# A change to a kernel

A Trainium2 kernel in Tile. Each change is traced through the code before it is run; then its result is given, and at the end why.

## The inputs

From the reference program:

~~~python
D_MODEL = 1024
BATCH = 1
SEQ = 512
DEPTH = 2
D_FF = 2816
PLE_DIM = 256
CONV_WIDTH = 3
CONV_CH = 512
S5_CH = 512
S5_GROUP = 16
S5_GROUPS = S5_CH // S5_GROUP
S5_STATE = 64
AB_IN = 3 * CONV_CH + S5_CH
N_HEADS = 8
HEAD_DIM = 128
N_KV_HEADS = 2
IDX_HEADS = 8
IDX_DIM = 64
TOPK_MAX = 256
Q_BLOCK = 128
C_SIZES = (N_HEADS * HEAD_DIM, N_KV_HEADS * HEAD_DIM, N_KV_HEADS * HEAD_DIM,
           IDX_HEADS * IDX_DIM, IDX_DIM, IDX_HEADS)
C_SPLITS = tuple(int(v) for v in np.cumsum(C_SIZES)[:-1])
C_IN = int(sum(C_SIZES))
ROPE_THETA = 500000.0
ROT_FRAC = 4
LN_EPS = 1e-5
DN_ALPHA = (2 * DEPTH) ** 0.25
DN_BETA = (8 * DEPTH) ** -0.25
N_EVEN = (DEPTH + 1) // 2
N_ODD = DEPTH // 2
kernel_name = 'hybrid_conv_s5_dsa_macaron_deepnorm'
~~~

The reference program's inputs, by name, type and shape:

~~~text
x: float32 [1, 512, 1024]
p: float32 [2, 1, 512, 256]
positions: int32 [1, 512]
ln_g: float32 [2, 3, 1024]
ln_b: float32 [2, 3, 1024]
ffn_w1: float32 [2, 2, 1024, 2816]
ffn_w3: float32 [2, 2, 1024, 2816]
ffn_w2: float32 [2, 2, 2816, 1024]
ple_w_proj: float32 [2, 256, 1024]
ple_w_gate: float32 [2, 1024, 1024]
ab_w_in: float32 [1, 1024, 2048]
ab_w_out: float32 [1, 1024, 1024]
conv_w: float32 [1, 3, 512]
s5_lam_re: float32 [1, 32, 64]
s5_lam_im: float32 [1, 32, 64]
s5_log_dt: float32 [1, 32]
s5_b_re: float32 [1, 32, 64, 16]
s5_b_im: float32 [1, 32, 64, 16]
s5_c_re: float32 [1, 32, 16, 64]
s5_c_im: float32 [1, 32, 16, 64]
s5_d: float32 [1, 512]
s5_w_glu: float32 [1, 512, 512]
s5_b_glu: float32 [1, 512]
c_w_in: float32 [1, 1024, 2120]
c_w_out: float32 [1, 1024, 1024]
~~~

## The kernel

This version passes the check below. Parts that the changes do not touch are left out, as marked.

~~~python
import math
from contextlib import ExitStack
import numpy as np
import concourse.bass as bass
import concourse.tile as tile
from concourse import mybir
from concourse._compat import with_exitstack
F = mybir.dt.float32
R = mybir.dt.float32r
I32 = mybir.dt.int32
AF = mybir.ActivationFunctionType
OP = mybir.AluOpType
P = 128
T = 512
HALF = T // 2
D = 1024
KD = D // P
FF = 2816
NF = FF // P
ALPHA = math.sqrt(2.0)
# ... lines 21 to 27 stand in the diff
FAR = -1.0e30
TOPK = 128
WI_SCALE = 8 ** -0.5 * 64 ** -0.5
QK_SCALE = P ** -0.5
def short_parts(x, n):
    out = []
    for _ in range(n):
        m, e = math.frexp(x)
        part = math.ldexp(math.floor(m * 256), e - 8)
        out.append(part)
        x -= part
# ... lines 39 to 49 stand in the diff
    def _load(self):
        i = self.loaded
        src = self.pieces[i]
        w = src.shape[-1]
        t = self.raw_pool.tile([P, WIDE], F, name="wraw", tag="wraw")
        self.nc.sync.dma_start(t[:, :w], src)
        self.raw[i] = (t, w)
        self.loaded += 1
    def _split(self):
# ... lines 59 to 61 left out
        t, w = self.raw.pop(i)
        hi = self.pool.tile([P, WIDE], R, name="whi", tag="whi")
        lo = self.pool.tile([P, WIDE], R, name="wlo", tag="wlo")
        self.nc.scalar.copy(hi[:, :w], t[:, :w])
        self.lo_engine.tensor_sub(lo[:, :w], t[:, :w], hi[:, :w].bitcast(F))
        self.got[i] = (hi, lo)
        self.split += 1
    def ahead(self):
        while self.loaded < min(self.n, self.freed + self.LOAD):
            self._load()
        while self.split < min(self.n, self.freed + self.SPLIT):
            self._split()
    def take(self):
        i = self.used
        while self.split <= i:
            self._split()
        self.used += 1
        return self.got.pop(i)
    def free(self, n=1):
        for _ in range(n):
            self.freed += 1
            self.ahead()
class Norm:
    def __init__(self, p, ln, h):
        self.p, self.ln, self.h = p, ln, h
        self.fwd, self.bk = {}, {}
        self.st = p.work.tile([P, 2, 2, 6], F, name="lnst")
    def banks(self, q):
        if q not in self.fwd:
            tag = "L" if q == 0 else ("U" if self.h == 0 else "D")
            self.fwd[q] = [self.p.bank(tag) for _ in range(2)]
        return self.fwd[q]
    def transposes(self, js):
        p = self.p
        for q in range(2):
            for j in js:
                t0 = self.h * HALF + q * P
                b = self.banks(q)[j // 4]
                p.nc.tensor.transpose(b[:, (j % 4) * P:(j % 4 + 1) * P], p.u[:, j, t0:t0 + P], p.ident)
# ... lines 101 to 111 stand in the diff
        v.tensor_scalar(y.bitcast(I32), y.bitcast(I32), -1.0, float(0x5F3759DF), op0=OP.mult, op1=OP.add)
        v.tensor_scalar(n, n, -0.5, None, op0=OP.mult)
        for _ in range(3):
            v.tensor_mul(z, y, y)
            v.tensor_mul(z, z, n)
            v.scalar_tensor_tensor(y, z, 1.5, y, op0=OP.add, op1=OP.mult)
        v.scalar_tensor_tensor(m, mv[:, :, 0], -1.0, y, op0=OP.mult, op1=OP.mult)
        self.y, self.m = y, m
        self.tn = [p.work.tile([P, D], F, name="tn", tag="t4") for _ in range(2)]
    def scale(self, c):
        nc = self.p.nc
        for q in range(2):
            o, i = self.tn[q][:, c * T:(c + 1) * T], self.banks(q)[c]
            y, m = self.y[:, q:q + 1], self.m[:, q:q + 1]
            if q == 0:
                nc.scalar.activation(o, i, AF.Identity, bias=m, scale=y)
            else:
# ... lines 129 to 135 stand in the diff
                p.nc.tensor.transpose(b[:, s * HALF + q * P:s * HALF + (q + 1) * P],
                                      self.tn[q][:, (2 * jp + s) * P:(2 * jp + s + 1) * P], p.ident)
    def out(self, jp):
        p, nc = self.p, self.p.nc
        cols = slice(self.h * HALF, (self.h + 1) * HALF)
        xh, xl = p.x
        for s in range(2):
# ... lines 143 to 170 stand in the diff
    def __init__(self, ctx, tc, a):
        self.ctx, self.tc, self.nc, self.a = ctx, tc, tc.nc, a
        nc = self.nc
        ctx.enter_context(tc.manual_schedule())
        self.keep = ctx.enter_context(tc.tile_pool(name="keep", bufs=1))
        self.work = ctx.enter_context(tc.tile_pool(name="work", bufs=2))
# ... lines 177 to 187 stand in the diff
        self.lnw = self.keep.tile([P, 6, 2, KD], F, name="lnw")
        self.bgs = None
        self.pending = None
    def bank(self, tag):
        return self.psum.tile([P, T], F, name=tag, tag=tag, bufs={"U": 4, "D": 2, "L": 2}[tag])
    def pair(self):
        return tuple(self.pairs.tile([P, KD, T], R, name=f"x{s}", tag=f"x{s}") for s in "hl")
    def bg(self, n=1):
        for _ in range(n):
            if self.bgs is not None and next(self.bgs, self) is self:
                self.bgs = None
    def bg_all(self):
        while self.bgs is not None:
            self.bg()
    def mm(self, out, w, x, ks, xs, cols, first=True, last=True):
        (wh, wl), (xh, xl) = w, x
        n = len(ks)
        for i, (k, xk) in enumerate(zip(ks, xs)):
            s = slice(k * P, (k + 1) * P)
            for j, (p, q) in enumerate(((wh, xh), (wh, xl), (wl, xh))):
# ... lines 208 to 213 stand in the diff
        self.mm(b, w, self.x, range(KD), range(KD), slice(0, T))
        self.ws.free()
        return b
    def group(self, done):
        ws = self.ws
        w = [ws.take() for _ in range(4)]
        p = [self.bank("U") for _ in range(4)]
        for h in range(2):
            cols = slice(h * HALF, (h + 1) * HALF)
            for m in range(0, 4, 2):
                for k in range(KD):
                    for q in (m, m + 1):
# ... lines 226 to 234 stand in the diff
        p = [self.bank("U") for _ in range(4)]
        for k in range(KD):
            for q in range(4):
                self.mm(p[q], w[q], self.x, [k], [k], slice(0, T), k == 0, k == KD - 1)
        for m in range(0, 4, 2):
            ws.free(2)
            done(m, p[m:m + 2])
    def split_pair(self, pair, j, src, lo=None):
        nc = self.nc
        hi, low = pair
        nc.scalar.copy(hi[:, j, :], src)
        (lo or nc.gpsimd).tensor_sub(low[:, j, :], src, hi[:, j, :].bitcast(F))
    def begin(self):
        nc, ws = self.nc, self.ws
        self.x = self.pair()
        ws._load()
        for k in range(KD):
            nc.sync.dma_start(self.u[:, k, :], self.a["x"][:, k, :])
            if k in (1, 3, 5):
                ws._load()
        nc.scalar.dma_start(self.lnw, self.a["lnw"])
        io = self.work.tile([P, P], I32, name="io", tag="t4")
        nc.gpsimd.iota(io, pattern=[[1, P]], base=0, channel_multiplier=-1)
        nc.vector.tensor_scalar(self.ident, io, 0.0, None, op0=OP.is_equal)
        ws._split()
        for k in range(KD):
            self.split_pair(self.x, k, self.u[:, k, :], nc.vector if k % 3 else nc.gpsimd)
            if k in (1, 3, 5):
                ws._split()
    def gate(self, pa, pb, g, i):
        nc = self.nc
        t = self.work.tile([P, 2, T], F, name="gt", tag="t4")
        nc.scalar.activation(t[:, 0], pa, AF.Silu)
        nc.vector.scalar_tensor_tensor(t[:, 1], t[:, 0], 0.5, pb, op0=OP.mult, op1=OP.mult)
        self.split_pair(g, i, t[:, 1])
    def ffn(self, ln, bg=0):
        ws = self.ws
        for c, (f0, f1) in enumerate(CHUNKS):
            g = self.pair()
            f = f0
            if c == 0:
                run = self.group if self.pending else self.group_whole
                run(lambda m, b: self.gate(b[0], b[1], g, m // 2))
                self.pending = None
# ... lines 279 to 287 left out
            if c < len(CHUNKS) - 1:
                for j in range(KD):
                    self.down(ws.take(), 0, g, range(n), j, c == 0)
                    ws.free()
                    self.bg(bg)
            else:
                self.bg_all()
                n -= TAIL
                per = KD // n
                for j in range(KD):
                    if j % per == 0:
                        w = ws.take()
                    self.down(w, (j % per) * n, g, range(n), j, False)
                    if j % per == per - 1:
                        ws.free()
                self.tail(g, n, ln)
    def down(self, w, k0, g, fs, j, first):
        d = self.bank("D")
        self.mm(d, w, g, range(k0, k0 + len(fs)), fs, slice(0, T))
        self.add_u(self.u[:, j, :], d, first)
    def add_u(self, u, d, first):
        if first:
            self.nc.vector.scalar_tensor_tensor(u, u, ALPHA, d, op0=OP.mult, op1=OP.add)
        else:
            self.nc.vector.tensor_add(u, u, d)
# ... lines 313 to 318 stand in the diff
            if h == 1:
                self.x = self.pair()
            for jp in range(4):
                d = self.bank("D")
                for s in range(2):
                    o = d[:, s * HALF:(s + 1) * HALF]
# ... lines 325 to 330 stand in the diff
                self.add_u(uu, d.rearrange("p (s t) -> p s t", s=2), False)
                if jp:
# ... lines 333 to 338 stand in the diff
        n, r, e = (pool.tile(shape, F, name=f"ex{s}", tag=f"e{s}") for s in "nre")
        c = pool.tile(shape, F, name="exc", tag="ec")
        v.tensor_scalar(c, x, -150.0, 100.0, op0=OP.max, op1=OP.min)
        v.tensor_scalar(n, c, 1.4426950408889634, ROUND, op0=OP.mult, op1=OP.add)
        yield
        v.tensor_scalar(n, n, ROUND, None, op0=OP.subtract)
        v.scalar_tensor_tensor(r, n, -0.693359375, c, op0=OP.mult, op1=OP.add)
        yield
        v.scalar_tensor_tensor(r, n, 2.12194440e-4, r, op0=OP.mult, op1=OP.add)
        v.tensor_scalar(n, n, -127.0, 128.0, op0=OP.max, op1=OP.min)
        yield
        v.tensor_scalar(n.bitcast(I32), n, 127.0, 8388608.0, op0=OP.add, op1=OP.mult)
        v.tensor_scalar(e, r, 1 / 5040, None, op0=OP.mult)
        yield
        for k in (720, 120, 24, 6, 2, 1):
            v.scalar_tensor_tensor(e, e, 1.0 / k, r, op0=OP.add, op1=OP.mult)
            yield
        v.scalar_tensor_tensor(out, e, 1.0, n, op0=OP.add, op1=OP.mult)
        yield
    def sin_cos(self, pool, sin, cos, x, shape):
        v = self.nc.vector
        n, r, q, s = (pool.tile(shape, F, name=f"sc{s}", tag=f"e{s}") for s in "nrec")
        src = x
        for big in (8192.0, 1.0):
            v.tensor_scalar(n, src, 1 / (math.pi * big), ROUND, op0=OP.mult, op1=OP.add)
# ... lines 364 to 366 left out
            for part in PI_PARTS:
                v.scalar_tensor_tensor(r, n, -part * big, src, op0=OP.mult, op1=OP.add)
                src = r
                yield
        v.tensor_scalar(s, n, 0.5, -0.25, op0=OP.mult, op1=OP.add)
        yield
        v.tensor_scalar(s, s, ROUND, ROUND, op0=OP.add, op1=OP.subtract)
        yield
        v.scalar_tensor_tensor(n, s, -2.0, n, op0=OP.mult, op1=OP.add)
        yield
        v.tensor_scalar(n, n, -2.0, 1.0, op0=OP.mult, op1=OP.add)
# ... lines 378 to 381 left out
        for out, k0 in ((sin, 15), (cos, 14)):
            v.tensor_scalar(out, q, (-1) ** (k0 // 2) / f(k0), None, op0=OP.mult)
            yield
            for k in range(k0 - 2, 1, -2):
                v.scalar_tensor_tensor(out, out, (-1) ** (k // 2) / f(k), q, op0=OP.add, op1=OP.mult)
                yield
        v.scalar_tensor_tensor(sin, sin, 1.0, r, op0=OP.add, op1=OP.mult)
# ... lines 389 to 391 left out
        v.scalar_tensor_tensor(cos, cos, 1.0, n, op0=OP.add, op1=OP.mult)
        yield
    def cmul(self, pool, out, a, b, shape, tag):
        v = self.nc.vector
        t = pool.tile(shape, F, name="cm", tag=tag)
# ... lines 397 to 401 left out
        t = pool.tile(shape, F, name="cm", tag=tag)
# ... lines 403 to 407 left out
    def s5_setup(self, es):
        nc, a = self.nc, self.a
        v = nc.vector
        pool = es.enter_context(self.tc.tile_pool(name="s5set", bufs=1))
        S = [P, 16]
        big = [pool.tile([P, 4096], F, name=f"big{i}", tag=f"big{i}") for i in range(2)]
# ... lines 414 to 418 left out
        t = {k: pool.tile(S, F, name=f"s5{k}") for k in
             ("dt", "mag", "th", "sn", "cs", "ar", "ai", "den", "fr", "fi", "x", "nr")}
# ... lines 421 to 428 left out
        yield from self.sin_cos(pool, t["sn"], t["cs"], t["th"], S)
        v.tensor_mul(t["ar"], t["mag"], t["cs"])
# ... lines 431 to 436 left out
        v.reciprocal(t["den"], t["den"])
        v.tensor_scalar(t["nr"], t["ar"], -1.0, None, op0=OP.add)
        yield
        for out, p, q, op in (("fr", "nr", "ai", OP.add), ("fi", "ai", "nr", OP.subtract)):
# ... lines 441 to 450 left out
        pt = [big[0][:, i * 2048:(i + 1) * 2048].rearrange("p (i k) -> p i k", k=P) for i in range(2)]
        tmp = big[1]
        e = [[pool.tile(S, F, name=f"e{i}{s}") for s in "ri"] for i in range(2)]
        def square(out, x):
# ... lines 455 to 457 left out
            v.scalar_tensor_tensor(out[1], x[0], 2.0, x[1], op0=OP.mult, op1=OP.mult)
        square(e[0], (t["cs"], t["sn"]))
# ... lines 460 to 462 left out
        v.memset(pt[0][:, :, 0:1], 1.0)
        v.memset(pt[1][:, :, 0:1], 0.0)
        cur, m = 1, 1
        while m < P:
            er, ei = (x[:, :, None].to_broadcast([P, 16, m]) for x in e[cur])
            lo = [x[:, :, 0:m] for x in pt]
            up = [x[:, :, m:2 * m] for x in pt]
# ... lines 470 to 487 left out
        packs = self.s5d = [self.dram.tile([P, 3584], F, name=f"s5d{i}") for i in range(4)]
        for f in range(4):
            for i in range(2):
                nc.gpsimd.dma_start(packs[f][:, i * 512:(i + 1) * 512].rearrange("p (q k) -> p q k", k=P),
                                    pt[i][:, 4 * f:4 * f + 4, :])
            yield
        C = [P, 16, 16]
# ... lines 495 to 504 stand in the diff
                rows = slice(64 * half, 64 * half + 64)
                o = dst[rows, :, 16 * half:16 * half + 16]
                if sign is None:
                    v.tensor_copy(o, src[rows])
# ... lines 509 to 532 stand in the diff
        cc = [[pool.tile(C, F, name=f"bb{i}{s}") for s in "ri"] for i in range(2)]
        c0 = [pool.tile([P, 16, 32], F, name=f"c0{s}") for s in "ri"]
        for s in range(2):
            nc.gpsimd.memset(c0[s], 0.0)
            v.tensor_copy(cc[0][s], bc[:, 2 + s])
            yield
        diagonal(c0[0], cc[0][0])
        yield
        diagonal(c0[1], cc[0][1], -1.0)
        yield
        for d in range(4):
            yield from self.cmul(pool, cc[1 - d % 2], ca, cc[d % 2], C, "cm")
            diagonal(CB[:, 0, :, d, :], cc[1 - d % 2][0])
            yield
            diagonal(CB[:, 1, :, d, :], cc[1 - d % 2][1], -1.0)
            yield
        yield
        for f in range(4):
            for r in range(2):
                nc.gpsimd.dma_start(packs[f][:, 2048 + r * 512:2048 + (r + 1) * 512],
                                    CB[:, r, 4 * f:4 * f + 4].rearrange("p i t c -> p (i t c)"))
        KB = big[0][:, :2048].rearrange("p (f d c) -> p f d c", f=4, d=4)
        nc.gpsimd.memset(KB, 0.0)
        yield
        pk = self.bank("L")
        for i in range(16):
# ... lines 559 to 568 stand in the diff
        for q in range(4):
            rows = slice(32 * q, 32 * q + 32)
            nc.scalar.copy(KB[rows, :, :, 32 * q:32 * q + 32],
                           pk[rows].rearrange("p (f d c) -> p f d c", f=4, d=4))
            yield
        for f in range(4):
            nc.gpsimd.dma_start(packs[f][:, 3072:3584], KB[:, f].rearrange("p d c -> p (d c)"))
        yield
    def mixer_ab(self, ln):
        nc, ws, a = self.nc, self.ws, self.a
        v = nc.vector
        es = ExitStack()
        pool = es.enter_context(self.tc.tile_pool(name="ab", bufs=1))
        small = pool.tile([P, 20], F, name="small")
# ... lines 583 to 588 stand in the diff
        def load(f):
            packs[f] = pool.tile([P, 3584], F, name="pack", tag="pack", bufs=2)
            nc.sync.dma_start(packs[f], self.s5d[f])
        load(0)
        load(1)
# ... lines 594 to 625 stand in the diff
                    v.tensor_tensor_scan(x, self.s5r[:, 4 * f + q:4 * f + q + 1].to_broadcast([P, P]), x, 0.0,
                                         op0=OP.mult, op1=OP.add)
            h = pool.tile([P, 2, 4, P + 2], F, name="hz", tag="hz", bufs=2)
            hz[f] = h
            nc.gpsimd.memset(h[:, :, :, 0:1], 0.0)
            t1 = self.work.tile([P, 2, T], F, name="m1", tag="t4")
            t2 = self.work.tile([P, 2, T], F, name="m2", tag="t4")
            v.tensor_mul(t1[:, 0], zz[:, 0], c)
            nc.gpsimd.tensor_mul(t1[:, 1], zz[:, 1], s)
            nc.gpsimd.tensor_mul(t2[:, 0], zz[:, 0], s)
            v.tensor_mul(t2[:, 1], zz[:, 1], c)
            t1, t2 = (t.rearrange("p r (q k) -> p r q k", q=4) for t in (t1, t2))
            v.tensor_sub(h[:, 0, :, 1:P + 1], t1[:, 0], t1[:, 1])
            nc.gpsimd.tensor_add(h[:, 1, :, 1:P + 1], t2[:, 0], t2[:, 1])
        def output(f):
# ... lines 641 to 647 stand in the diff
                                 start=d == 0, stop=False, skip_group_check=True)
            h = hz.pop(f)
            for t in range(4):
                for r in range(2):
                    for q in range(4):
# ... lines 653 to 659 stand in the diff
            self.split_pair(Y, 4 + f, z[:, f])
            if f + 2 < 4:
                load(f + 2)
        conv = {}
        def hc(ct):
            b = self.whole()
            conv[ct] = pool.tile([P, T], F, name="hc")
            nc.scalar.copy(conv[ct], b)
        def gc(ct):
            b = self.whole()
            uu = pool.tile([P, T + 2], F, name="uu")
            vv = pool.tile([P, T], F, name="vv")
            nc.gpsimd.memset(uu[:, 0:2], 0.0)
            v.tensor_mul(uu[:, 2:], conv[ct], b)
            conv[ct] = vv
            v.tensor_scalar(vv, uu[:, 0:T], cw[:, ct, 0:1], None, op0=OP.mult)
            for j in (1, 2):
                v.scalar_tensor_tensor(vv, uu[:, j:j + T], cw[:, ct, j:j + 1], vv, op0=OP.mult, op1=OP.add)
        def gb(ct):
            b = self.whole()
            vv = conv.pop(ct)
# ... lines 681 to 688 left out
        for i in range(2):
            w = ws.take()
            for s in range(2):
                b = self.bank("U")
                self.mm(b, w, Y, range(4 * s, 4 * s + 4), range(4, 8), slice(0, T))
                banks.append(b)
            ws.free()
        for f in range(4):
            t = self.work.tile([P, 2, T], F, name="gl", tag="t4")
            nc.scalar.activation(t[:, 0], banks[f], AF.Sigmoid, bias=bglu[:, f:f + 1])
            v.tensor_mul(t[:, 1], t[:, 0], z[:, f])
            self.split_pair(Y, 4 + f, t[:, 1])
        for j in range(KD):
            if j % 2 == 0:
                w = ws.take()
            self.down(w, (j % 2) * 4, Y, range(4), j, True)
            if j % 2:
                ws.free()
        self.tail(Y, 4, ln)
        es.close()
    def rope_setup(self, pool):
# ... lines 710 to 721 left out
        for i in range(2):
            sin, cos = self.rope[i]
            v.tensor_scalar(ang, pf, cst[:, i:i + 1], None, op0=OP.mult)
            yield
            yield from self.sin_cos(pool, sin, cos, ang, S)
            v.tensor_scalar(sin, sin, cst[:, 2 + i:3 + i], None, op0=OP.mult)
            yield
    def turn(self, x, i):
        nc = self.nc
        sin, cos = self.rope[i]
        rows = slice(0, 32 if i == 0 else P)
        mask = [(r + 16) % 32 if i == 0 else (r ^ 8 if r < 16 else r) for r in range(32)]
        sh = self.work.tile([P, 2, T], F, name="sh", tag="t4")
        nc.vector.stream_shuffle(sh[rows, 0], x[rows], mask)
        nc.vector.tensor_mul(sh[rows, 0], sh[rows, 0], sin[rows])
        nc.gpsimd.tensor_mul(sh[rows, 1], x[rows], cos[rows])
        nc.gpsimd.tensor_add(x[rows], sh[rows, 0], sh[rows, 1])
    def mixer_dsa(self, ln):
        nc, ws = self.nc, self.ws
        v = nc.vector
        es = ExitStack()
        pool = es.enter_context(self.tc.tile_pool(name="dsa", bufs=1))
        qi = pool.tile([P, 4, T], F, name="qi", tag="wide", bufs=2)
        ki = pool.tile([P, T], F, name="ki")
        q = pool.tile([P, 8, T], F, name="q")
        k = pool.tile([P, 2, T], F, name="k")
        vs = pool.tile([P, 4, 2 * P], F, name="vs")
        wi = pool.tile([P, 4, 8], F, name="wi")
        bias = [pool.tile([P, (i + 1) * P], F, name=f"bias{i}") for i in range(4)]
        nc.gpsimd.memset(bias[0], 0.0)
        nc.gpsimd.affine_select(bias[0], bias[0], pattern=[[-1, P]], compare_op=OP.is_ge, fill=FAR,
                                base=0, channel_multiplier=1)
# ... lines 754 to 775 stand in the diff
            sc = bias[i]
            for h in range(8):
                rows = slice(64 * (h % 2), 64 * (h % 2) + 64)
                b = self.bank("DL"[h % 2])
                nc.tensor.matmul(b[:, :n], lhsT=qi[rows, h // 2, i * P:(i + 1) * P], rhs=ki[rows, :n],
                                 start=True, stop=True)
                r = pool.tile([P, T], F, name="relu", bufs=2)
                nc.scalar.activation(r[:, :n], b[:, :n], AF.Relu)
                if h == 0:
                    v.tensor_scalar(sc, r[:, :n], wi[:, i, h:h + 1], None, op0=OP.mult)
                else:
                    v.scalar_tensor_tensor(sc, r[:, :n], wi[:, i, h:h + 1], sc, op0=OP.mult, op1=OP.add)
            nc.gpsimd.affine_select(sc[:, i * P:], sc[:, i * P:], pattern=[[-1, P]], compare_op=OP.is_ge,
                                    fill=NEG, base=0, channel_multiplier=1)
            m8 = pool.tile([P, 8], F, name="m8", bufs=2)
            for _ in range(TOPK // 8):
                v.max(m8, sc)
                v.match_replace(sc, in_to_replace=m8, in_values=sc, imm_value=TAKEN)
            v.tensor_scalar(sc, sc, -3.2e38, FAR, op0=OP.is_gt, op1=OP.mult)
# ... lines 795 to 799 left out
            have(q[:, h], self.whole(), 0)
        choose(3)
        for h in range(4, 8):
            have(q[:, h], self.whole(), 0)
        O = self.pair()
        pr = {}
# ... lines 806 to 825 stand in the diff
                for r in range(4):
                    nc.tensor.transpose(b[:, r * P:(r + 1) * P], pt[:, r, c * P:(c + 1) * P], self.ident)
                tt = pool.tile([P, T], F, name="relu", bufs=2)
                nc.scalar.copy(tt, b)
                nc.tensor.matmul(o, lhsT=vs[:, c, g * P:(g + 1) * P], rhs=tt, start=c == 0, stop=c == i)
            oo = [x[:, 4 * g:4 * g + 4, i * P:(i + 1) * P] for x in O]
            o = o.rearrange("p (r t) -> p r t", r=4)
            nc.scalar.copy(oo[0], o)
            v.tensor_sub(oo[1], o, oo[0].bitcast(F))
        steps = [(i, g) for i in range(4) for g in range(2)]
# ... lines 836 to 842 stand in the diff
            if j % 2 == 0:
                w = ws.take()
            self.down(w, (j % 2) * 4, O, range(4), j, True)
            if j % 2:
                ws.free()
        self.tail(O, 4, ln)
        es.close()
    def embed_load(self, layer, es):
        nc = self.nc
        pool = es.enter_context(self.tc.tile_pool(name=f"ple{layer}", bufs=1))
        pt = pool.tile([P, 2, T], F, name="pt")
        nc.gpsimd.dma_start(pt, self.a["p"][layer])
        pp = tuple(pool.tile([P, 2, T], R, name=f"p{s}") for s in "hl")
        for j in range(2):
            self.split_pair(pp, j, pt[:, j])
        self.pp_in = pp
        self.pp = pool.tile([P, KD, T], F, name="pp")
    def embed(self, last):
        nc, ws = self.nc, self.ws
        v = nc.vector
        for j in range(KD):
            if j % 4 == 0:
                w = ws.take()
            b = self.bank("U")
            self.mm(b, w, self.pp_in, range((j % 4) * 2, (j % 4) * 2 + 2), range(2), slice(0, T))
            if j % 4 == 3:
# ... lines 869 to 874 stand in the diff
            b = self.whole()
            t = self.work.tile([P, 2, T], F, name="pl", tag="t4")
            nc.scalar.activation(t[:, 0], b, AF.Sigmoid)
            v.tensor_mul(t[:, 1], t[:, 0], self.pp[:, j])
            v.tensor_add(self.u[:, j], self.u[:, j], t[:, 1])
            if last:
# ... lines 881 to 884 left out
def tiles_of(w):
    k, m = w.shape
    return list(w.reshape(k // P, P, m // P, P).transpose(2, 1, 0, 3).reshape(m // P, P, k))
def cut_rows(w, k0, k1):
    k, m = w.shape
    n = 8 // (k1 - k0)
    w = w.reshape(k // P, P, m // P, P)[k0:k1].transpose(1, 2, 0, 3)
    return [w[:, j:j + n].reshape(P, 1024) for j in range(0, m // P, n)]
def pieces_ffn(w1, w3, w2):
    out = []
    a = [tiles_of(w) for w in (w1, w3)]
    for c, (f0, f1) in enumerate(CHUNKS):
        for f in range(f0, f1):
            out += [a[0][f], a[1][f]]
        if c < len(CHUNKS) - 1:
            out += cut_rows(w2, f0, f1)
        else:
            out += cut_rows(w2, f0, f1 - TAIL) + cut_rows(w2, f1 - TAIL, f1)
    return out
def pieces_ab(w_in, w_glu, w_out):
    t = tiles_of(w_in)
# ... lines 906 to 909 left out
def pieces_ple(wp, wg):
    return cut_rows(wp, 0, 2) + tiles_of(wg)
def features(x):
    t, d = x.shape
    return np.ascontiguousarray(x.T.reshape(d // P, P, t).transpose(1, 0, 2))
def s5_layout(lam_re, lam_im, log_dt, b_re, b_im, c_re, c_im):
    def states(x):
        return x.reshape(16, P).T
    prm = np.stack([states(lam_re), states(lam_im), states(np.repeat(log_dt[:, None], 64, 1))], 1)
    bc = [x.reshape(16, P, 16).transpose(1, 0, 2) for x in (b_re, b_im)]
# ... lines 920 to 932 stand in the diff
    out = np.zeros((P, 4), np.float32)
    for i, (dim, size) in enumerate(((32, P), (16, 64))):
        half = dim // 2
        inv = (500000.0 ** (-np.arange(0, dim, 2, dtype=np.float32) / dim)).astype(np.float32)
        for at in range(0, P, size):
            out[at:at + dim, i] = np.concatenate([inv, inv])
            out[at:at + half, 2 + i] = -1.0
            out[at + half:at + dim, 2 + i] = 1.0
    return out
@with_exitstack
def trunk(ctx, tc, a):
    p = Program(ctx, tc, a)
# ... lines 945 to 956 left out
    pool = es.enter_context(tc.tile_pool(name="rope", bufs=1))
    p.rope = [[pool.tile([P, T], F, name=f"rope{i}{s}") for s in "sc"] for i in range(2)]
    tmp = ExitStack()
    p.bgs = p.rope_setup(tmp.enter_context(tc.tile_pool(name="ropetmp", bufs=1)))
# ... lines 961 to 968 left out
    es.close()
def device_inputs(z):
    w1, w3, w2 = z["ffn_w1"], z["ffn_w3"], z["ffn_w2"]
    pieces = []
    for i in range(2):
        pieces += pieces_ffn(w1[i, 0], w3[i, 0], w2[i, 0])
# ... lines 975 to 981 stand in the diff
    s5p, s5bc = s5_layout(*(z["s5_" + n][0] for n in ("lam_re", "lam_im", "log_dt", "b_re", "b_im", "c_re", "c_im")))
    small = np.concatenate([columns(z["s5_d"][0]), columns(z["s5_b_glu"][0]),
# ... lines 984 to 1003 stand in the diff
    got = np.asarray(r.results[0]["out"])
    return np.ascontiguousarray(got.transpose(2, 1, 0).reshape(1, T, D))
~~~

## The check

Each version is built for the chip and then run in the instruction-level simulator with its race detector on. The run must end, and the outputs must be finite and agree with the reference within bounds. A version can fail by a data race, a semaphore race, a deadlock, NaN or inf, wrong values, a read of memory that it has not written, or a refusal by the build. The simulator fills memory that was never written with NaN and refuses most reads of bytes that still belong to an earlier tile. Tile gives a tile its slot at its first write; tiles of one tag take their slots in the order in which the code first writes them, while other ready work may be reordered; a deadlock over slots is found when the kernel is built.

## Change 1, to the kernel above

~~~diff
--- before.py
+++ after.py
@@ -21,7 +21,7 @@
 EPS = 1e-5
 CHUNKS = ((0, 8), (8, 16), (16, 22))
 TAIL = 4
-WIDE = 1056
+WIDE = 1024
 ROUND = 12582912.0
 NEG = -3.0e38
 TAKEN = -3.39e38
@@ -39,11 +39,11 @@
     return out + [float(np.float32(x))]
 PI_PARTS = short_parts(math.pi, 4)
 class Stream:
-    LOAD, SPLIT = 6, 3
+    LOAD, SPLIT = 6, 4
     def __init__(self, nc, ctx, tc, pieces):
         self.nc, self.pieces, self.n = nc, pieces, len(pieces)
-        self.raw_pool = ctx.enter_context(tc.tile_pool(name="wraw", bufs=4))
-        self.pool = ctx.enter_context(tc.tile_pool(name="wsplit", bufs=4))
+        self.raw_pool = ctx.enter_context(tc.tile_pool(name="wraw", bufs=3))
+        self.pool = ctx.enter_context(tc.tile_pool(name="wsplit", bufs=5))
         self.raw, self.got = {}, {}
         self.loaded = self.split = self.used = self.freed = 0
         self.lo_engine = nc.vector
@@ -101,11 +101,13 @@
     def stats(self, c):
         for q in range(2):
             self.p.nc.vector.bn_stats(self.st[:, q, c, :], self.banks(q)[c])
+    def variance(self):
+        p, v = self.p, self.p.nc.vector
+        self.mv = p.work.tile([P, 2, 2], F, name="lnmv")
+        for q in range(2):
+            v.bn_aggr(self.mv[:, q, :], self.st[:, q])
     def rstd(self):
-        p, v = self.p, self.p.nc.vector
-        mv = p.work.tile([P, 2, 2], F, name="lnmv")
-        for q in range(2):
-            v.bn_aggr(mv[:, q, :], self.st[:, q])
+        p, v, mv = self.p, self.p.nc.vector, self.mv
         n, y, z, m = (p.work.tile([P, 2], F, name=f"ln{s}") for s in "nyzm")
         v.tensor_scalar(n, mv[:, :, 1], EPS, None, op0=OP.add)
         v.tensor_scalar(y.bitcast(I32), n.bitcast(I32), 1, None, op0=OP.logical_shift_right)
@@ -129,7 +131,7 @@
                 nc.vector.tensor_scalar(o, i, y, m, op0=OP.mult, op1=OP.add)
     def back(self, jp):
         p = self.p
-        b = p.bank(("U", "L")[jp // 2] if self.h == 0 else ("L", "D")[jp // 2])
+        b = p.bank("U" if self.h == 0 else ("L", "D")[jp // 2])
         self.bk[jp] = b
         for s in range(2):
             for q in range(2):
@@ -143,28 +145,34 @@
             j = 2 * jp + s
             b = self.bk[jp][:, s * HALF:(s + 1) * HALF]
             gam, bet = (p.lnw[:, self.ln, i, j:j + 1] for i in range(2))
-            if s:
+            if jp % 2:
                 nc.scalar.activation(p.u[:, j, cols], b, AF.Identity, bias=bet, scale=gam)
             else:
                 nc.vector.tensor_scalar(p.u[:, j, cols], b, gam, bet, op0=OP.mult, op1=OP.add)
         js = slice(2 * jp, 2 * jp + 2)
         nc.scalar.copy(xh[:, js, cols], p.u[:, js, cols])
-        nc.gpsimd.tensor_sub(xl[:, js, cols], p.u[:, js, cols], xh[:, js, cols].bitcast(F))
+        (nc.gpsimd if jp % 2 else nc.vector).tensor_sub(
+            xl[:, js, cols], p.u[:, js, cols], xh[:, js, cols].bitcast(F))
     def step(self, i):
         if i == 0:
             self.transposes((6, 7))
             self.stats(1)
+            self.variance()
+        elif i == 4:
+            self.back(0)
+            self.back(1)
+        elif i == 5:
+            self.back(2)
+            self.back(3)
+    def after(self, i):
+        if i == 1:
             self.rstd()
             self.scale(0)
             self.scale(1)
         elif i == 4:
-            self.back(0)
-            self.back(1)
             self.out(0)
             self.out(1)
         elif i == 5:
-            self.back(2)
-            self.back(3)
             self.out(2)
             self.out(3)
 class Program:
@@ -177,11 +185,10 @@
         self.psum = ctx.enter_context(tc.tile_pool(name="psum", bufs=1, space=bass.MemoryType.PSUM))
         self.dram = ctx.enter_context(tc.tile_pool(name="dram", bufs=1, space=bass.MemoryType.DRAM))
         self.pairs = ctx.enter_context(tc.tile_pool(name="pairs", bufs=2))
-        wts, wv = a["wts"], a["wv"]
+        wts = a["wts"]
         pieces = [wts[i] for i in range(wts.shape[0])]
-        at = a["wv_at"]
-        if at is not None:
-            pieces = pieces[:at] + [wv[0], wv[1]] + pieces[at:]
+        if a["narrow"] is not None:
+            pieces[a["narrow"]] = pieces[a["narrow"]][:, :64]
         self.ws = Stream(nc, ctx, tc, pieces)
         self.u = self.keep.tile([P, KD, T], F, name="u")
         self.ident = self.keep.tile([P, P], F, name="ident")
@@ -208,6 +215,14 @@
                 self.nc.tensor.matmul(out, lhsT=p[:, s], rhs=q[:, xk, cols],
                                       start=first and i == 0 and j == 0,
                                       stop=last and i == n - 1 and j == 2)
+    def token_major(self, out, w, n, t):
+        per = KD // len(w)
+        for k in range(KD):
+            c = slice((k % per) * n, (k % per + 1) * n)
+            xh, xl = (x[:, k, t * P:(t + 1) * P] for x in self.x)
+            wh, wl = (x[:, c] for x in w[k // per])
+            for j, (x, y) in enumerate(((xh, wh), (xh, wl), (xl, wh))):
+                self.nc.tensor.matmul(out, lhsT=x, rhs=y, start=k == 0 and j == 0, stop=k == KD - 1 and j == 2)
     def whole(self):
         w = self.ws.take()
         b = self.bank("U")
@@ -226,9 +241,11 @@
                         self.mm(p[q][:, cols], w[q], self.x, [k], [k], cols, k == 0, k == KD - 1)
                     if h == 0 and k % 2:
                         self.pending.step(2 * m + k // 2)
+                        self.pending.after(2 * m + k // 2)
                 if h:
                     ws.free(2)
                     done(m, p[m:m + 2])
+            ws.lo_engine = self.nc.vector
     def group_whole(self, done):
         ws = self.ws
         w = [ws.take() for _ in range(4)]
@@ -313,6 +330,7 @@
     def tail(self, g, g0, ln):
         ws, u = self.ws, self.u
         w = [ws.take() for _ in range(4)]
+        ws.lo_engine = self.nc.gpsimd
         lns = [Norm(self, ln, h) for h in range(2)]
         for h in range(2):
             cols = slice(h * HALF, (h + 1) * HALF)
@@ -325,6 +343,8 @@
                     self.mm(o, w[jp], g, range(s * TAIL, (s + 1) * TAIL), range(g0, g0 + TAIL), cols)
                     if h == 1:
                         lns[0].step(2 * jp + s)
+                        if s == 0:
+                            lns[0].after(2 * jp)
                 if h == 1:
                     ws.free()
                 uu = u[:, 2 * jp:2 * jp + 2, cols]
@@ -333,6 +353,8 @@
                     lns[h].transposes((2 * jp - 2, 2 * jp - 1))
                 if jp == 2:
                     lns[h].stats(0)
+                if h == 1:
+                    lns[0].after(2 * jp + 1)
         self.pending = lns[1]
     def exp_of(self, pool, out, x, shape):
         v = self.nc.vector
@@ -495,10 +517,11 @@
         ca = [x[:, :, None].to_broadcast(C) for x in (t["ar"], t["ai"])]
         cf = [x[:, :, None].to_broadcast(C) for x in (t["fr"], t["fi"])]
         bb = [[pool.tile(C, F, name=f"bb{i}{s}") for s in "ri"] for i in range(2)]
-        bd = [[pool.tile([P, 16, 32], F, name=f"bd{i}{s}") for s in "ri"] for i in range(2)]
-        for i in range(2):
-            for s in range(2):
-                nc.gpsimd.memset(bd[i][s], 0.0)
+        b0 = [pool.tile([P, 16, 32], F, name=f"b0{s}") for s in "ri"]
+        for s in range(2):
+            nc.gpsimd.memset(b0[s], 0.0)
+        bd = big[1].rearrange("p (r i t c) -> p r i t c", r=2, i=16, t=4)
+        nc.gpsimd.memset(big[1], 0.0)
         yield
         def diagonal(dst, src, sign=None):
             for half in range(2):
@@ -509,24 +532,26 @@
                 else:
                     v.tensor_scalar(o, src[rows], sign, None, op0=OP.mult)
         yield from self.cmul(pool, bb[0], cf, (bc[:, 0], bc[:, 1]), C, "cm")
-        SB = big[0].rearrange("p (f t r s) -> p f t r s", f=4, t=4, r=2)
+        for s in range(2):
+            diagonal(b0[s], bb[0][s])
+            yield
         for d in range(4):
-            dst = bd[0] if d == 0 else bd[1]
             for s in range(2):
-                diagonal(dst[s], bb[d % 2][s])
-                yield
-            yield
-            for s in range(2):
-                b = self.bank("L")
-                for f in range(4):
-                    nc.tensor.transpose(b[:, f * P:(f + 1) * P],
-                                        dst[s][:, 4 * f:4 * f + 4, :].rearrange("p q c -> p (q c)"), self.ident)
-                nc.scalar.copy(SB[:, :, 3 - d, s, :], b.rearrange("p (f s) -> p f s", f=4))
+                diagonal(bd[:, s, :, 3 - d, :], bb[d % 2][s])
                 yield
             if d < 3:
                 yield from self.cmul(pool, bb[1 - d % 2], ca, bb[d % 2], C, "cm")
+        yield
+        SB = big[0].rearrange("p (f r q s) -> p f r q s", f=4, r=2, q=4)
         for f in range(4):
-            nc.gpsimd.dma_start(packs[f][:, 1024:2048], SB[:, f].rearrange("p t r s -> p (t r s)"))
+            for s in range(2):
+                b = self.bank("L")
+                for q in range(4):
+                    nc.tensor.transpose(b[:, q * P:(q + 1) * P],
+                                        bd[:, s, 4 * f + q].rearrange("p t c -> p (t c)"), self.ident)
+                nc.scalar.copy(SB[:, f, s], b.rearrange("p (q s) -> p q s", q=4))
+                yield
+            nc.gpsimd.dma_start(packs[f][:, 1024:2048], SB[:, f].rearrange("p r q s -> p (r q s)"))
         yield
         CB = big[1].rearrange("p (r i t c) -> p r i t c", r=2, i=16, t=4)
         nc.gpsimd.memset(big[1], 0.0)
@@ -559,10 +584,10 @@
             f, q = divmod(i, 4)
             o = pk[32 * q:32 * q + 32, f * P:(f + 1) * P]
             for r in range(2):
-                nc.tensor.matmul(o[:, 32:], lhsT=bd[0][r][:, i, :], rhs=CB[:, r, i, 0:3, :].rearrange("p t c -> p (t c)"),
+                nc.tensor.matmul(o[:, 32:], lhsT=b0[r][:, i, :], rhs=CB[:, r, i, 0:3, :].rearrange("p t c -> p (t c)"),
                                  start=r == 0, stop=r == 1, tile_position=(0, 32 * q), skip_group_check=True)
             for r in range(2):
-                nc.tensor.matmul(o[:, :32], lhsT=bd[0][r][:, i, :], rhs=c0[r][:, i, :],
+                nc.tensor.matmul(o[:, :32], lhsT=b0[r][:, i, :], rhs=c0[r][:, i, :],
                                  start=r == 0, stop=r == 1, tile_position=(0, 32 * q), skip_group_check=True)
             if q == 3:
                 yield
@@ -583,6 +608,7 @@
         nc.gpsimd.dma_start(small, a["abs"])
         skip, bglu, cw = small[:, 0:4], small[:, 4:8], small[:, 8:20].rearrange("p (c j) -> p c j", j=3)
         us = pool.tile([P, 4, 4, P], F, name="us")
+        ut = {}
         z = pool.tile([P, 4, T], F, name="z")
         Y = self.pair()
         packs = {}
@@ -594,32 +620,38 @@
         def have_u(m, b):
             for i in range(2):
                 nc.scalar.copy(us[:, m + i], b[i].rearrange("p (k t) -> p t k", t=4))
+                if m == 0:
+                    along(i)
+        def along(f):
+            ut[f] = pool.tile([P, 4, P], F, name="ut", bufs=2)
+            for q in range(4):
+                for t in range(4):
+                    (nc.scalar.copy if t % 2 else nc.vector.tensor_copy)(
+                        ut[f][32 * t:32 * t + 32, q, :], us[32 * q:32 * q + 32, f, t, :])
         self.group(have_u)
         self.pending = None
         hz = {}
         def states(f):
             pk = packs[f]
-            SB = pk[:, 1024:2048].rearrange("p (t r s) -> p t r s", t=4, r=2)
-            b = [self.bank(t) for t in "DLDL"]
+            SB = pk[:, 1024:2048].rearrange("p (r q s) -> p r q s", r=2, q=4)
+            b = [self.bank("D") for _ in range(2)]
+            uu = ut.pop(f)
             for r in range(2):
-                for t in range(4):
-                    for q in range(4):
-                        rows = slice(32 * q, 32 * q + 32)
-                        nc.tensor.matmul(b[q][:, r * P:(r + 1) * P], lhsT=SB[rows, t, r, :],
-                                         rhs=us[rows, f, t, :], start=t == 0, stop=t == 3)
-            cs = pk[:, 0:1024].rearrange("p (r q k) -> p r q k", r=2, q=4)
+                for q in range(4):
+                    nc.tensor.matmul(b[r][:, q * P:(q + 1) * P], lhsT=SB[:, r, q, :], rhs=uu[:, q, :],
+                                     start=True, stop=True)
+            if f < 2:
+                along(f + 2)
             c, s = pk[:, 0:512], pk[:, 512:1024]
-            t1 = self.work.tile([P, 4, 2, P], F, name="m1", tag="t4")
-            t2 = self.work.tile([P, 4, 2, P], F, name="m2", tag="t4")
+            t1 = self.work.tile([P, 2, T], F, name="m1", tag="t4")
+            t2 = self.work.tile([P, 2, T], F, name="m2", tag="t4")
             zz = pool.tile([P, 2, T], F, name="zz")
-            for q in range(4):
-                x = b[q][:, :2 * P].rearrange("p (r k) -> p r k", r=2)
-                v.tensor_mul(t1[:, q], x, cs[:, :, q, :])
-                v.tensor_mul(t2[:, q, 0], x[:, 1], cs[:, 0, q, :])
-                v.tensor_mul(t2[:, q, 1], x[:, 0], cs[:, 1, q, :])
-            zq = zz.rearrange("p r (q k) -> p r q k", q=4)
-            nc.gpsimd.tensor_add(zq[:, 0], t1[:, :, 0], t1[:, :, 1])
-            nc.gpsimd.tensor_sub(zq[:, 1], t2[:, :, 0], t2[:, :, 1])
+            v.tensor_mul(t1[:, 0], b[0], c)
+            v.tensor_mul(t1[:, 1], b[1], s)
+            nc.gpsimd.tensor_add(zz[:, 0], t1[:, 0], t1[:, 1])
+            v.tensor_mul(t2[:, 0], b[1], c)
+            v.tensor_mul(t2[:, 1], b[0], s)
+            nc.gpsimd.tensor_sub(zz[:, 1], t2[:, 0], t2[:, 1])
             for r in range(2):
                 for q in range(4):
                     x = zz[:, r, q * P:(q + 1) * P]
@@ -641,7 +673,7 @@
             pk = packs.pop(f)
             CB = pk[:, 2048:3072].rearrange("p (r i t c) -> p r i t c", r=2, i=4, t=4)
             KB = pk[:, 3072:3584].rearrange("p (d c) -> p d c", d=4)
-            b = self.bank("U")
+            b = self.bank("L")
             u = us[:, f].rearrange("p t k -> p (t k)")
             for d in range(4):
                 nc.tensor.matmul(b[:, d * P:], lhsT=KB[:, d, :], rhs=u[:, :(4 - d) * P],
@@ -653,7 +685,7 @@
                         nc.tensor.matmul(b[32 * q:32 * q + 32, t * P:(t + 1) * P], lhsT=CB[:, r, q, t, :],
                                          rhs=h[:, r, q, 0:P], start=False,
                                          stop=t == 3 and r == 1, tile_position=(0, 32 * q), skip_group_check=True)
-            y = pool.tile([P, T], F, name="y")
+            y = self.work.tile([P, T], F, name="y", tag="t4")
             v.scalar_tensor_tensor(y, u, skip[:, f:f + 1], b, op0=OP.mult, op1=OP.add)
             nc.scalar.activation(z[:, f].rearrange("p (k t) -> p t k", t=4), y.rearrange("p (t k) -> p t k", t=4),
                                  AF.Gelu_apprx_tanh)
@@ -754,22 +786,26 @@
         def have(dst, b, i):
             nc.scalar.copy(dst, b)
             self.turn(dst, i)
+        w = [None]
+        def weigh(ts):
+            if w[0] is None:
+                w[0] = ws.take()
+            for t in ts:
+                b = self.bank("U")
+                self.token_major(b[:, :8], w, 8, t)
+                nc.scalar.activation(wi[:, t], b[:, :8], AF.Copy, scale=WI_SCALE)
+        weigh((0, 1))
         self.group(lambda m, b: [have(qi[:, m + i], b[i], 1) for i in range(2)])
         self.pending = None
+        weigh((2, 3))
+        ws.free()
         have(ki, self.whole(), 1)
         ws.lo_engine = nc.gpsimd
-        w = [ws.take() for _ in range(2)]
+        w2 = [ws.take() for _ in range(2)]
         for t in range(4):
             b = self.bank("U")
-            for kk in range(KD):
-                c = slice((kk % 4) * 264, (kk % 4 + 1) * 264)
-                xh, xl = (x[:, kk, t * P:(t + 1) * P] for x in self.x)
-                wh, wl = (x[:, c] for x in w[kk // 4])
-                for j, (x, y) in enumerate(((xh, wh), (xh, wl), (xl, wh))):
-                    nc.tensor.matmul(b[:, :264], lhsT=x, rhs=y, start=kk == 0 and j == 0,
-                                     stop=kk == KD - 1 and j == 2)
+            self.token_major(b[:, :256], w2, 256, t)
             nc.scalar.copy(vs[:, t], b[:, :256])
-            nc.scalar.activation(wi[:, t], b[:, 256:264], AF.Copy, scale=WI_SCALE)
         ws.free(2)
         def choose(i):
             n = (i + 1) * P
@@ -806,20 +842,26 @@
         def scores(i, g):
             n = (i + 1) * P
             pt = pool.tile([P, 4, T], F, name="pt", tag="wide", bufs=2)
-            pr[i, g] = pt
+            m, s = (pool.tile([P, 4], F, name=x, bufs=2) for x in ("mx", "sm"))
+            pr[i, g] = pt, s
             for r in range(4):
                 b = self.bank("U")
                 nc.tensor.matmul(b[:, :n], lhsT=q[:, 4 * g + r, i * P:(i + 1) * P], rhs=k[:, g, :n],
                                  start=True, stop=True)
-                m, s = (pool.tile([P, 1], F, name=x, bufs=4) for x in ("mx", "sm"))
+                v.tensor_tensor_reduce(pt[:, r, :n], b[:, :n], bias[i], 1.0, FAR, op0=OP.add, op1=OP.max,
+                                       accum_out=m[:, r:r + 1])
+            v.tensor_scalar(m, m, -QK_SCALE, None, op0=OP.mult)
+            for r in range(4):
                 x = pt[:, r, :n]
-                v.tensor_tensor_reduce(x, b[:, :n], bias[i], 1.0, FAR, op0=OP.add, op1=OP.max, accum_out=m)
-                v.tensor_scalar(m, m, -QK_SCALE, None, op0=OP.mult)
-                nc.scalar.activation(x, x, AF.Exp, bias=m, scale=QK_SCALE, accum_out=s)
-                v.reciprocal(s, s)
-                v.tensor_scalar(x, x, s, None, op0=OP.mult)
+                nc.scalar.activation(x, x, AF.Exp, bias=m[:, r:r + 1], scale=QK_SCALE, accum_out=s[:, r:r + 1])
+        def normal(i, g):
+            pt, s = pr[i, g]
+            v.reciprocal(s, s)
+            for r in range(4):
+                x = pt[:, r, :(i + 1) * P]
+                v.tensor_scalar(x, x, s[:, r:r + 1], None, op0=OP.mult)
         def values(i, g):
-            pt = pr.pop((i, g))
+            pt, _ = pr.pop((i, g))
             o = self.bank("D")
             for c in range(i + 1):
                 b = self.bank("L")
@@ -836,7 +878,9 @@
         for n, s in enumerate(steps):
             scores(*s)
             if n:
+                normal(*steps[n - 1])
                 values(*steps[n - 1])
+        normal(*steps[-1])
         values(*steps[-1])
         ws.lo_engine = v
         for j in range(KD):
@@ -869,6 +913,7 @@
                 ws.free()
             self.pending.step(j)
             nc.scalar.copy(self.pp[:, j], b)
+            self.pending.after(j)
         self.pending = None
         new = None if last else self.pair()
         for j in range(KD):
@@ -920,13 +965,15 @@
     bc += [x.transpose(0, 2, 1).reshape(16, P, 16).transpose(1, 0, 2) for x in (c_re, c_im)]
     return np.ascontiguousarray(prm), np.ascontiguousarray(np.stack(bc, 1))
 def pieces_dsa(w_in, w_out):
-    ki = w_in[:, 1536 + 512:1536 + 576]
-    out = tiles_of(w_in[:, 1536:2048]) + tiles_of(np.concatenate([ki, ki], 1))
+    ki = w_in[:, 2048:2112]
+    def rows(w):
+        return w.reshape(-1, P, w.shape[1]).transpose(1, 0, 2).reshape(P, -1)
+    wi = np.zeros((P, WIDE), np.float32)
+    wi[:, :64] = rows(w_in[:, 2112:2120])
+    out = [wi] + tiles_of(w_in[:, 1536:2048]) + tiles_of(np.concatenate([ki, ki], 1))
+    out += [rows(w_in[:512, 1280:1536]), rows(w_in[512:, 1280:1536])]
     out += tiles_of(w_in[:, 1024:1280]) + tiles_of(w_in[:, :1024])
     return out + cut_rows(w_out, 0, 4) + cut_rows(w_out, 4, 8)
-def values_dsa(w_in):
-    w = np.concatenate([w_in[:, 1280:1536], w_in[:, 2112:2120]], 1)
-    return np.ascontiguousarray(w.reshape(2, 4, P, 264).transpose(0, 2, 1, 3).reshape(2, P, WIDE))
 def columns(x):
     return x.reshape(-1, P).T
 def rope_constants():
@@ -975,7 +1022,7 @@
         if i == 0:
             pieces += pieces_ab(z["ab_w_in"][0], z["s5_w_glu"][0], z["ab_w_out"][0])
         else:
-            at = len(pieces) + 5
+            narrow = len(pieces)
             pieces += pieces_dsa(z["c_w_in"][0], z["c_w_out"][0])
         pieces += pieces_ffn(w1[i, 1], w3[i, 1], w2[i, 1])
         pieces += pieces_ple(z["ple_w_proj"][i], z["ple_w_gate"][i])
@@ -984,20 +1031,20 @@
                             z["conv_w"][0].reshape(3, 4, P).transpose(2, 1, 0).reshape(P, 12)], 1)
     lnw = np.stack([z["ln_g"].reshape(6, KD, P), z["ln_b"].reshape(6, KD, P)], 1).transpose(3, 0, 1, 2)
     c = np.ascontiguousarray
-    return at, {
-        "wts": np.stack(pieces), "wv": values_dsa(z["c_w_in"][0]), "x": features(z["x"][0]),
+    return narrow, {
+        "wts": np.stack(pieces), "x": features(z["x"][0]),
         "p": np.stack([features(z["p"][i, 0]) for i in range(2)]), "pos": c(z["positions"][0].astype(np.int32)),
         "lnw": c(lnw), "abs": c(small), "s5p": s5p, "s5bc": s5bc, "ropec": rope_constants(),
     }
 def kernel(**inputs):
     import concourse.bacc as bacc
     from concourse.bass_utils import run_bass_kernel_spmd
-    at, arrays = device_inputs({k: np.asarray(v) for k, v in inputs.items()})
+    narrow, arrays = device_inputs({k: np.asarray(v) for k, v in inputs.items()})
     nc = bacc.Bacc("TRN2", target_bir_lowering=False, num_devices=1)
     a = {n: nc.dram_tensor(n, x.shape, mybir.dt.from_np(x.dtype), kind="ExternalInput").ap()
          for n, x in arrays.items()}
     a["out"] = nc.dram_tensor("out", (P, KD, T), F, kind="ExternalOutput").ap()
-    a["wv_at"] = at
+    a["narrow"] = narrow
     with tile.TileContext(nc) as tc:
         trunk(tc, a)
     r = run_bass_kernel_spmd(nc, [arrays], core_ids=[0])
~~~

### Trace

1. Hunks, in order.
 - `WIDE` 1056 to 1024. `SPLIT` 3 to 4. `wraw` 4 to 3 slots, `wsplit` 4 to 5 slots for each of `whi` and `wlo`.
 - `Norm`: `variance` is parted from `rstd`, `step` from a new `after`, and h=0 `back` uses only tag U. `out` alternates engines by `jp`.
 - `Program.__init__`: `wv` is gone and one piece is sliced to 64 columns. `token_major` is new.
 - `group` and `tail`: `after` calls and `lo_engine` switches.
 - `s5_setup`: `b0` replaces `bd[0]`, `bd` moves into `big[1]`, and SB takes the layout `(f r q s)`.
 - `mixer_ab`: `ut`/`along`, states on two D banks, output on L, `y` on tag t4.
 - `mixer_dsa`: `weigh`, 256-column values, softmax statistics in [P,4] tiles, `normal`. `embed`: `after`. Host: `pieces_dsa` and `narrow`.

2. Raw slots in steady state. `ahead` loads to freed+6 before splitting to freed+4. Before that split the previous trip had reached freed+3, so pieces freed+3, +4 and +5 are raw: three, against 3 slots. First trip after `begin`: loaded 4, split 4; `free` gives freed=1, loads 4, 5, 6, then splits 4. Three again.

3. `begin` makes four loads (one, then k = 1, 3, 5) before the first `ws._split()`. Can load 3 block for ever? It needs raw slot 0, released by split 0, which the code writes later. Split 0 is an ACT copy and a DVE subtract that need only load 0 and a fresh `whi`/`wlo` slot. On ACT only the `lnw` DMA stands before it; on DVE only `ident`, fed by the iota. Loads of u6 and u7 may queue on sync behind load 3, but split 0 reads neither. Ready work on ACT and DVE does not queue behind a write on sync that lacks its slot, so there is no cycle; the cost is a delay.

4. Split slots in `mixer_dsa`, the largest holding. Call the narrow piece f. `weigh((0, 1))` takes f and `group` takes f+1..f+4: five held, five slots. In h=1, m=0, `ws.free(2)` makes freed f+2, so piece f+5 is split while f still waits for `weigh((2, 3))`. Does f+5 wait for f? That would be a cycle, because `weigh` needs a U bank emptied by an ACT copy behind that split. Slots come from a free pool, and f+1 and f+2 have had their last matmul by then, so one of their slots serves. After m=2, f, f+5, f+6 and f+7 are held: four. The final `ws.free()` makes freed f+5, matching `have(ki, self.whole(), 1)`.

5. Narrow data. `rows(w_in[:, 2112:2120])` gives column k*8+c. `token_major` with one weight has per=8 and slices k*8 to k*8+8: k=0 is 0:8, k=4 is 32:40, k=7 is 56:64. The load writes `:w` with w=64 and both split writes stop at 64, so no unwritten byte is read. For values, per=4 and slices are (k%4)*256, ending at 1024. The order wi, four qi, ki, two v, two k, eight q matches the takes. Does `weigh((0, 1))` read x too early? Tokens 0..255 were written by `lns[0].out` in `tail`; t=2, 3 come after the group has run `pending`.

6. Norm banks. In h=0, forward q=1 holds two U and q=0 both L. `after(1)` scales them, then `back(0..1)` at step 4 and `back(2..3)` at step 5 fill four U banks. The two forward U banks have their last reads in `scale`, emitted earlier. In h=1, forward uses L and D, and back reuses L for jp 0, 1 and D for 2, 3, again after `scale`. In `tail`, `lns[1]` holds one D from jp=1. The second D slot is first written at jp=3 after that trip's `add_u`, so the rotating `d` has released it.
 `self.mv` is written at step 0 and read at `after(1)` in `tail`, `group` and `embed` alike. `out` on `jp % 2` keeps every operand on DVE, ACT or GpSimd; the GpSimd subtract reads only SBUF.

7. S5 input. `big[1]` has 4096 = 2*16*4*32 elements. It is cleared before the diagonals, and d=0, 1, 3 go to t=3, 2, 0. Each transpose takes a contiguous 128 columns (t c), so SB row is 32t+c; `along` writes `ut` row 32t+c, column block q, from `us` row 32q+c. The contraction therefore runs over t and c as the four accumulated matmuls did. Starts are multiples of 32 and each copy has one input, so the two-input quadrant hazard of the Trainium skill's VectorE page does not arise. CB clears `big[1]` after the last SB transpose; the later kernel matmuls read `b0`, which CB leaves alone.

8. States. `b[r]` holds 4*128 columns, one bank, and each 128-column block is a closed one-matmul group. The Trainium skill's PSUM page says a starting matmul clears bits over the bank but not data, so earlier blocks keep their values. Formulae: t1 = xr*c and xi*s, added; t2 = xi*c and xr*s, subtracted; unchanged. `ut` has two slots: `along(0)` and `along(1)` at m=0, then `along(2)` after states(0)'s matmuls. D banks return after the four DVE products. `y` takes a t4 slot freed by earlier SBUF work.

9. Space is near the limit in `ab`, so bytes per partition, tiny tiles padded to 32. Outside: u 16384, ident 512, lnw 384, s5r about 64, norm smalls 512, t4 8192, pairs 65536, wsplit 40960, wraw 12288: 144832. `ab`: small 96, us 8192, z 8192, pack 28672, ut 4096, zz 4096, hz 8320, hc 2048, uu 2080, vv 2048: 67840. Sum 212672 against about 208 KiB, at most a few hundred bytes to spare. The Trainium skill's SBUF page gives 208 only approximately, and lines 681 to 688 are unseen, so this remains a risk. The `dsa` sum, 144832 + rope 8192 + 52544, is 205568. `s5set` loses 4096 for `b0` against `bd`.

10. Softmax. `m` column r is written by the reduce before the joint scaling, and `s` column r by Exp before `reciprocal`. `scores(n)` then `normal(n-1)` and `values(n-1)` keep two `s` and two `pt` alive, within two slots. The pt of step 1 takes the slot of `qi`, whose last use is `choose(3)`, earlier. The last step gets its own `normal` before `values`.

11. Weighing. No value, order or slot fault was followed to an end. The riskiest new access is the split of piece f+5 while the narrow piece is held, closed by `ws.free(2)` standing after the last matmuls on f+1 and f+2. Remaining doubts are the thin byte margin and the fourth early load. The forecast is a pass.

Verdict before the run: it passes the check (chance of passing: 73 in 100).

### Result

The version passed the check.

## Why change 1 passed

A near version deadlocked:

~~~text
DeadlockException: Deadlock detected!
Tile L_10252 (needed by I-10253, InstMatmult from kernel.py::225) is waiting for a slot of tag 'L' (without tag= or offset=, a tile's tag is its name) of pool 'psum' (bufs=2); all of that tag's slots are held by L_10116, L_10117.
Tile wraw_10527 (needed by I-10528, InstDMACopy from kernel.py::55) is waiting for a slot of tag 'wraw' (without tag= or offset=, a tile's tag is its name) of pool 'wraw' (bufs=3); all of that tag's slots are held by wraw_10177, wraw_10223, wraw_10525.
If the tiles on a line above must be live at the same time, raise bufs= for their tag or give some of them another tag.
  line 1048, in kernel: with tile.TileContext(nc) as tc:
~~~

From that version to this one:

~~~diff
--- before.py
+++ after.py
@@ -792,5 +792,5 @@
                 w[0] = ws.take()
             for t in ts:
-                b = self.bank("L")
+                b = self.bank("U")
                 self.token_major(b[:, :8], w, 8, t)
                 nc.scalar.activation(wi[:, t], b[:, :8], AF.Copy, scale=WI_SCALE)
~~~

The riskiest place is `weigh((0, 1))`, which runs before `self.group(...)` while the previous tail's `self.pending` is still open. That norm has h=1, so `tag = "L" if q == 0 else ("U" if self.h == 0 else "D")` gives it both L and both D banks. They hold transposes until `self.scale(0)` and `self.scale(1)` in `after(1)`, called from inside the group. Only U is free: `lns[0]` read its last U banks in its `out` calls in `tail`, and the group has not begun. `b = self.bank("U")` therefore takes slots that earlier code releases.

The near version asked for `self.bank("L")`. Its message says a matmul in `token_major` waits for L, with both slots held by L_10116 and L_10117; these are likely the pending norm's two q=0 banks, since the message does not name their owner. Their release stands in code written after the waiting matmul. The stalled wraw load is likely a consequence: the stream cannot advance.

The rule is Tile's: tiles of one tag get slots in written order, and under `tc.manual_schedule()` each engine issues its instructions in written order, with `"L": 2` from the code. The run pins the tag.

On a chip. No chip run of this version is shown, and a pass in the simulator leaves that open.

The trace in hindsight. No step decided it squarely. Step 6 noted that h=1 "forward uses L and D" and step 4 that `weigh` "needs a U bank", but they were never joined: before the group, L and D are both full, two slots each, and U alone is free. The riskiest access named in step 11, the split of piece f+5, is not the one the near version broke on. The byte sums recount to 212672 and 205568, and the three raw and five split slots hold. The pass settles, for the checker, the doubts left open: the thin byte margin in `ab`, which rested on left-out lines, and the fourth early load, which rested on split 0 standing on ACT and DVE and not behind load 3 on sync.

To carry over. When matmuls are added before the code that finishes a half-done norm, list the PSUM tags that norm still holds there and check that the new tile's tag has a slot whose release is written earlier.
